# A change to a kernel

A Trainium2 kernel in Tile. Each change is traced through the code before it is run; then its result is given, and at the end why.

## The inputs

From the reference program:

~~~python
D_MODEL = 1024
BATCH = 1
SEQ = 128
DEPTH = 1
DEC_BATCH = 1
DEC_SEQ = 1024
PAST_LEN = 128
GRID_W = 64
N_HEADS_A = 8
DK_A = 64
DV_A = 2 * DK_A
E_A = N_HEADS_A * DV_A
N_HEADS_R = 8
DK_R = 64
DV_R = 2 * DK_R
E_R = N_HEADS_R * DV_R
CHUNK = 128
Q_BLOCK = 128
ROPE_BASE = 10000.0
QA_W = N_HEADS_A * 2 * DK_A
KA_W = N_HEADS_A * 2 * DK_A
VA_W = E_A
ZA_W = E_A
QR_W = N_HEADS_R * DK_R
KR_W = N_HEADS_R * DK_R
VR_W = E_R
ZR_W = E_R
IN_W = QA_W + KA_W + VA_W + ZA_W + QR_W + KR_W + VR_W + ZR_W
IN_SPLITS = (QA_W, QA_W + KA_W, QA_W + KA_W + VA_W, QA_W + KA_W + VA_W + ZA_W,
             QA_W + KA_W + VA_W + ZA_W + QR_W, QA_W + KA_W + VA_W + ZA_W + QR_W + KR_W,
             QA_W + KA_W + VA_W + ZA_W + QR_W + KR_W + VR_W)
DEEPNORM_ALPHA = (2.0 * DEPTH) ** 0.25
DEEPNORM_BETA = (8.0 * DEPTH) ** -0.25
MOD_EPS = 1e-6
LN_EPS = 1e-5
kernel_name = "diff_retention_adaln_prefix_step"
F32 = jnp.float32
_first_inputs = setup_inputs
~~~

The reference program's inputs, by name, type and shape:

~~~text
x_prompt: float32 [1, 128, 1024]
x_sample: float32 [1, 1024, 1024]
cache_attn_k: float32 [1, 1, 128, 8, 128]
cache_attn_v: float32 [1, 1, 128, 8, 128]
state_ret_fwd: float32 [1, 1, 8, 64, 128]
state_ret_bwd: float32 [1, 1, 8, 64, 128]
c: float32 [1, 1024]
c_ctx: float32 [1024]
w_mod: float32 [1, 1024, 3072]
b_mod: float32 [1, 3072]
w_in: float32 [1, 1024, 7168]
lam_params: float32 [1, 4, 64]
subln_g: float32 [1, 128]
ret_decay: float32 [1, 2, 8]
ret_gn_g: float32 [1, 1024]
w_pa: float32 [1, 1024, 1024]
w_pr: float32 [1, 1024, 1024]
w_gate: float32 [1, 1024, 2048]
b_gate: float32 [1, 2048]
w_out: float32 [1, 1024, 1024]
ln_g: float32 [1, 1024]
ln_b: float32 [1, 1024]
~~~

## The kernel

This version passes the check below. Parts that the changes do not touch are left out, as marked.

~~~python
import heapq
import math
from contextlib import ExitStack
import numpy as np
import concourse.bass as bass
import concourse.tile as tile
from concourse import mybir
from concourse._compat import with_exitstack
F32 = mybir.dt.float32
F32R = mybir.dt.float32r
AF = mybir.ActivationFunctionType
ALU = mybir.AluOpType
AX = mybir.AxisListType
PSUM = bass.MemoryType.PSUM
P = 128
D = 1024
KT = D // P
NL = 1024
NT = NL + P
NTILE = NT // P
NH = 8
CW = 384
NC = NT // CW
GRID_W = 64
ROPE_BASE = 10000.0
LAM_INIT = 0.8 - 0.6 * math.exp(-0.3 * 0)
ALPHA = 2.0 ** 0.25
MOD_EPS = 1e-6
LN_EPS = 1e-5
SWAP = [i ^ 1 for i in range(32)]
class Sched:
    LAG = 0.2
    def __init__(self):
        self.t = 0.0
        self.e = {"act": 0.0, "dve": 0.0, "pool": 0.0}
        self.q = []
        self.n = 0
        self.banks = {}
        self.pend = {}
        self.ready = {}
    def op(self, eng, cost, after=None):
        s = max(self.e[eng], self.t + self.LAG if after is None else after)
        self.e[eng] = s + cost
        return self.e[eng] + self.LAG
    def later(self, at, fn, tag=None):
        h = [fn]
        heapq.heappush(self.q, (at, self.n, h))
        self.n += 1
        if tag is not None:
            self.pend.setdefault(tag, []).append(h)
    @staticmethod
    def call(h):
        if h:
            h.pop()()
    def guard(self, tag, bufs):
        h = self.pend.get(tag, [])
        while len(h) >= bufs:
            self.call(h.pop(0))
    def due(self):
        while self.q and self.q[0][0] <= self.t:
            self.call(heapq.heappop(self.q)[2])
    def flush(self):
        while self.q:
            t, _, h = heapq.heappop(self.q)
            if h:
                self.t = max(self.t, t)
                self.call(h)
    def bank(self, tag):
        tok = [None]
        self.banks.setdefault(tag, []).append(tok)
        return tok
    def room(self, tag, bufs):
        h = self.banks.get(tag, [])
        if len(h) < bufs:
            return 0.0
        tok = h[-bufs]
        return lambda: tok[0]
    def spawn(self, gen):
        self.live.insert(0, gen)
    def run(self, streams, until):
        live = self.live = list(streams)
# ... lines 82 to 100 left out
def hybrid_step(ctx: ExitStack, tc: tile.TileContext, I: dict, O: dict):
    nc = tc.nc
    sch = Sched()
    done = {}
    def mm(out, lhsT, rhs, start, stop):
        n = rhs.free_size()
        sch.t += max(n / 2400, 0.107) if lhsT.dtype == F32R else max(n / 600, 0.214)
        nc.tensor.matmul(out, lhsT=lhsT, rhs=rhs, start=start, stop=stop)
    def tpose(out, in_):
        sch.t += 0.107
        nc.tensor.transpose(out, in_, ident)
    def act(out, in_, func=AF.Copy, after=None, **kw):
        nc.scalar.activation(out, in_, func, **kw)
        extra = sum(not isinstance(v, (int, float)) for v in kw.values())
        return sch.op("act", 0.06 + out.free_size() / 1200 + 0.09 * extra, after)
    def v_tt(out, a, b, op, after=None):
        nc.vector.tensor_tensor(out, a, b, op=op)
        return sch.op("dve", 0.07 + out.free_size() / 960, after)
    def v_ts(out, a, s1, s2, op0, op1=None, after=None, fast=False):
        kw = {} if op1 is None else {"op1": op1}
        nc.vector.tensor_scalar(out, a, s1, s2, op0=op0, **kw)
        return sch.op("dve", 0.12 + out.free_size() / (1920 if fast else 960), after)
    def v_stt(out, a, s, b, op0, op1, after=None, **kw):
        nc.vector.scalar_tensor_tensor(out, a, s, b, op0=op0, op1=op1, **kw)
        return sch.op("dve", 0.12 + a.free_size() / 960, after)
    def v_recip(out, a, after=None):
        nc.vector.reciprocal(out, a)
        return sch.op("dve", 0.07 + out.free_size() * 0.00625, after)
    def v_bn(out, a, after=None):
        nc.vector.bn_stats(out, a)
        return sch.op("dve", 0.07 + a.free_size() / 960, after)
    def p_tt(out, a, b, op, after=None):
        nc.gpsimd.tensor_tensor(out, a, b, op=op)
        return sch.op("pool", 0.2 + out.free_size() * (0.17 if op == ALU.pow else 0.00205), after)
    def p_ts(out, a, s1, op0, after=None):
        nc.gpsimd.tensor_scalar(out, a, s1, None, op0=op0)
        return sch.op("pool", 0.2 + out.free_size() * 0.0013, after)
    def hi_of(out, src, after=None):
        return act(out, src, after=after)
    def lo_of(eng, out, src, hi, after=None):
        return (v_tt if eng == "v" else p_tt)(out, src, hi.bitcast(F32), ALU.subtract, after)
    def rstd_of(out, var, eps, after=None):
        f = p_ts(out, var, eps, ALU.add, after)
        return p_tt(out, out, mhalf[:, 0:out.free_size()], ALU.pow, f)
    def dma(out, in_):
        nc.sync.dma_start(out=out, in_=in_)
# ... lines 147 to 157 left out
    const = ctx.enter_context(tc.tile_pool(name="const", bufs=1))
    big = ctx.enter_context(tc.tile_pool(name="big", bufs=1))
    wp = ctx.enter_context(tc.tile_pool(name="wp", bufs=2))
    pz = ctx.enter_context(tc.tile_pool(name="pz", bufs=1))
    PS = {}
    def psum_pool(es, tag, bufs):
        pool = es.enter_context(tc.tile_pool(name="ps_" + tag, bufs=bufs, space=PSUM, reuse_waits="tile"))
        PS[tag] = (pool, bufs)
        sch.banks.pop(tag, None)
    def room(tag):
        return sch.room(tag, PS[tag][1])
    def psum(tag, shape=(P, 512)):
        return PS[tag][0].tile(list(shape), F32, tag=tag, name=tag), sch.bank(tag)
    def room_of(tag):
        r = room(tag)
        return r() if callable(r) else r
    def bank_for_dense():
        dense_tags.append(dense_tags.pop(0))
        return dense_tags[-1]
    def psum_now(tag):
        t, tok = psum(tag)
        tok[0] = 0.0
        return t
# ... lines 181 to 183 left out
    Y = big.tile([P, 2, KT, NT], F32R, name="Y")
    ident = const.tile([P, P], F32, name="ident")
    ones = const.tile([P, 2], F32, name="ones")
    mhalf = const.tile([P, 16], F32, name="mhalf")
    bg = const.tile([P, 16], F32, name="bg")
    bm = const.tile([P, 24], F32, name="bm")
    subg = const.tile([P, 1], F32, name="subg")
    gng = const.tile([P, NH], F32, name="gng")
    nlam = const.tile([P, 1], F32, name="nlam")
    class Job:
        def __init__(self, kind, srcs, rhs, evac, gate=None, pool2=None, pre=None):
            self.kind, self.srcs, self.rhs, self.evac = kind, srcs, rhs, evac
            self.gate, self.pool2, self.pre = gate, pool2, pre
            self.raw, self.hi, self.lo = [], [], []
            self.ready = 0.0
        def load(self):
            for s in self.srcs:
                r = wp.tile([P, 1024], F32, tag="raw", name="raw", bufs=3)
                dma(r, s)
                self.raw.append(r)
        def split(self):
            for i, r in enumerate(self.raw):
                pool = self.pool2 if i else wp
                h = pool.tile([P, 1024], F32R, tag="whi", name="whi")
                l = pool.tile([P, 1024], F32R, tag="wlo", name="wlo")
                f = hi_of(h, r)
                self.ready = lo_of("p", l, r, h, f)
                self.hi.append(h)
                self.lo.append(l)
        def views(self):
            n = KT if self.kind == "W" else 4
            return [[t.rearrange("p (k c) -> p k c", k=n) for t in x] for x in (self.hi, self.lo)]
        def k_step(self, ps, hi, lo, k, cs):
            mm(ps, hi[0][:, k, :], self.rhs()[:, 0, k, cs], k == 0, False)
            mm(ps, hi[0][:, k, :], self.rhs()[:, 1, k, cs], False, False)
            mm(ps, lo[0][:, k, :], self.rhs()[:, 0, k, cs], False, k == KT - 1)
        def run(self):
# ... lines 221 to 236 left out
            else:
                for i in range(NTILE):
                    ts = slice(i * P, (i + 1) * P)
                    tag = bank_for_dense()
                    yield lambda: room_of(tag)
                    ps, tok = psum(tag)
                    for k in range(KT):
                        h, l = hi[k // 4][:, k % 4, :], lo[k // 4][:, k % 4, :]
                        r = self.rhs()
                        mm(ps[:, :256], r[:, 0, k, ts], h, k == 0, False)
                        mm(ps[:, :256], r[:, 0, k, ts], l, False, False)
                        mm(ps[:, :256], r[:, 1, k, ts], h, False, k == KT - 1)
                        if k % 4 == 3 and k < KT - 1:
                            yield 0
                    tok[0] = self.evac(i, ps[:, :256])
                    yield 0
    def dense(nxt, mark):
# ... lines 254 to 256 left out
        ahead.load()
        cur.split()
        while cur is not None:
            if ahead is not None:
                ahead.split()
                after = nxt()
                if after is not None:
# ... lines 264 to 269 left out
            cur, ahead = ahead, after
        done[mark] = True
    def y_of():
        return Y
    def phase_h(first):
        es = ExitStack()
        p0 = es.enter_context(tc.tile_pool(name="p0", bufs=1, reuse_waits="tile"))
        with es:
            xnT = p0.tile([P, KT, NT], F32, name="xnT")
            cond = p0.tile([P, KT, 2], F32, name="cond")
            sc = p0.tile([P, KT, 2], F32, name="sc")
            sh = p0.tile([P, KT, 2], F32, name="sh")
            xt = []
            def p0x(name):
                return p0.tile([P, D], F32, tag="xt", name=name, bufs=6)
            def load_x(i):
                t = p0x("xt")
                dma(t, I["x"][i])
                xt.append(t)
            load_x(0)
            dma(ident, I["ident"])
            dma(cond, I["cond"])
            for i in range(1, 6):
                load_x(i)
            nc.gpsimd.memset(ones, 1.0 / P)
            nc.gpsimd.memset(mhalf, -0.5)
            wm = {}
            def load_wm(j):
                for kind, nm in ((1, "w_scale"), (0, "w_shift")):
                    t = p0.tile([P, KT, P], F32, tag="wm", name="wm", bufs=5)
                    dma(t, I[nm][j] if kind else I[nm][j].rearrange("p (k c) -> p k c", c=P))
                    wm[kind, j] = t
            act(sc, cond, AF.Tanh, scale=0.5)
            v_stt(sc, sc, 1.0, cond, ALU.add, ALU.mult)
            v_ts(sc, sc, 0.5, None, ALU.mult)
            nrm = {}
            def stats(i):
                st = p0.tile([P, 2, 6], F32, tag="st", name="st", bufs=2)
                for g in range(2):
                    v_bn(st[:, g, :], xt[i][:, g * 512:(g + 1) * 512])
                mv = p0.tile([P, 2], F32, tag="mv", name="mv", bufs=3)
                nc.vector.bn_aggr(mv, st)
                rs = p0.tile([P, 2], F32, tag="rs", name="rs", bufs=3)
                rstd_of(rs[:, 0:1], mv[:, 1:2], MOD_EPS)
                nrm[i] = (mv, rs)
            scb = []
            stats(0)
            for i in range(NTILE):
                if i + 1 < NTILE:
                    stats(i + 1)
                mv, rs = nrm.pop(i)
                if i % 2:
                    v_stt(rs[:, 1:2], mv[:, 0:1], -1.0, rs[:, 0:1], ALU.mult, ALU.mult)
                    act(xt[i], xt[i], AF.Identity, scale=rs[:, 0:1], bias=rs[:, 1:2])
                else:
                    v_ts(xt[i], xt[i], mv[:, 0:1], rs[:, 0:1], ALU.subtract, ALU.mult, fast=True)
                for g in range(2):
                    tp = psum_now("tp")
                    for k in range(4):
                        kk = g * 4 + k
                        tpose(tp[:, k * P:(k + 1) * P], xt[i][:, kk * P:(kk + 1) * P])
                    act(xnT[:, g * 4:(g + 1) * 4, i * P:(i + 1) * P],
                        tp.rearrange("p (k c) -> p k c", k=4))
                if i + 6 < NTILE:
                    load_x(i + 6)
                if i == 2:
                    dma(bm, I["b_mod"])
                    load_wm(0)
                    first[0].load()
                    load_wm(1)
                    first[1].load()
                if i in (2, 3):
                    t = p0x("scb")
                    dma(t, I["cond_rows"][i - 2].partition_broadcast(P))
                    scb.append(t)
                if i == 5:
                    first[0].split()
                if i == 6:
                    for r in range(2):
                        th = pz.tile([P, NT], F32, tag="o_sb", name="th", bufs=2)
                        act(th[:, :D], scb[r], AF.Tanh, scale=0.5)
                        v_stt(scb[r], th[:, :D], 1.0, scb[r], ALU.add, ALU.mult)
            first[1].split()
            def mod(j):
                ps = psum_now("tp")
                for k in range(KT):
                    mm(ps[:, 0:2], wm[1, j][:, k, :], sc[:, k, :], k == 0, k == KT - 1)
                m1 = p0.tile([P, 2], F32, tag="mod", name="mod", bufs=2)
                w = wm[0, j].rearrange("p k c -> p (k c)")
                for r in range(2):
                    v_stt(p0x("junk"), w, 0.5, scb[r], ALU.mult, ALU.mult, accum_out=sh[:, j, r:r + 1])
                v_ts(m1, ps[:, 0:2], bm[:, 8 + j:9 + j], 1.0, ALU.add, ALU.add)
                v_ts(sh[:, j, :], sh[:, j, :], bm[:, j:j + 1], None, ALU.add)
                if j + 2 < KT:
                    load_wm(j + 2)
                hf = pz.tile([P, NT], F32, tag="o_sb", name="hf", bufs=2)
                for r, (a, b) in enumerate(((0, NL), (NL, NT))):
                    v_ts(hf[:, a:b], xnT[:, j, a:b], m1[:, r:r + 1], sh[:, j, r:r + 1], ALU.mult, ALU.add, fast=True)
                hi_of(Y[:, 0, j, :], hf)
                lo_of("p", Y[:, 1, j, :], hf, Y[:, 0, j, :])
            acc = [[psum_now(("dn", "dx", "a", "a", "a", "a")[3 * n + c]) for c in range(NC)] for n in range(2)]
            vw = [j.views() for j in first]
            mod(0)
            for k in range(KT):
                if k + 1 < KT:
                    mod(k + 1)
                for n, j in enumerate(first):
                    for c in range(NC):
                        j.k_step(acc[n][c][:, :CW], *vw[n], k, slice(c * CW, (c + 1) * CW))
        return acc
    def phase_a():
        es_ps = ExitStack()
        psum_pool(es_ps, "a", 4)
        psum_pool(es_ps, "dx", 1)
        R = {}
        P_A = {}
        def r_job(nm, p):
            def evac(c, ps):
                if c == 0:
                    R[nm, p] = P_A["pa"].tile([P, NT], F32, tag=nm, name=nm)
                f = act(R[nm, p][:, c * CW:(c + 1) * CW], ps)
                if c == NC - 1:
                    done[nm, p] = f
                return f
            return Job("W", [I["w_" + nm][p]], y_of, evac,
                       gate=lambda: 0.0 if p == 0 or ("core", 2 * p - 1) in done else None)
        def load_small():
            dma(bg, I["b_gate"])
            dma(subg, I["subln_g"])
            dma(gng, I["ret_gn_g"])
            p_ts(bg, bg, 0.5, ALU.mult)
            p_ts(subg, subg, (1.0 - LAM_INIT) * 0.25, ALU.mult)
            p_ts(gng, gng, 0.25, ALU.mult)
        first = [r_job("qr", 0), r_job("kr", 0)]
        acc = phase_h(first)
        es = ExitStack()
        pa = es.enter_context(tc.tile_pool(name="pa", bufs=1, reuse_waits="tile"))
        pw2 = es.enter_context(tc.tile_pool(name="pw2", bufs=1, reuse_waits="tile"))
        P_A["pa"] = pa
        for n, j in enumerate(first):
            for c in range(NC):
                j.evac(c, acc[n][c][:, :CW])
        dense_tags.append("dx")
        rc = pa.tile([P, NL], F32, name="rc")
        rsn = pa.tile([P, NL], F32, name="rsn")
        lg = pa.tile([P, 32], F32, name="lg")
        DT = pa.tile([P, NH, P], F32, name="DT")
        RE = pa.tile([P, 2, P], F32, name="RE")
        kdec = pa.tile([P, 16], F32, name="kdec")
        g128 = pa.tile([P, NH], F32, name="g128")
        def decays():
            rd = I["ret_decay"]
            dec = pa.tile([P, 32], F32, name="dec")
# ... lines 423 to 428 left out
            kx = pa.tile([P, 16], F32, name="kx")
            dma(kx, I["ret_kexp"])
            lp = pa.tile([P, 4, 64], F32, name="lp")
            dma(lp, I["lam_params"].partition_broadcast(P))
            dma(RE, I["ret_const"][:, 4:6])
            cst = pa.tile([P, 4, P], F32, tag="inn", name="cst", bufs=2)
# ... lines 435 to 437 left out
            lpr = pa.tile([P, 2, 64], F32, name="lpr")
            v_tt(lpr, lp[:, 0:4:2, :], lp[:, 1:4:2, :], ALU.mult)
            sm = pa.tile([P, 2], F32, name="lsm")
# ... lines 441 to 443 left out
            y = pa.tile([P, 32], F32, name="y")
# ... lines 445 to 447 left out
            s = pa.tile([P, 32], F32, name="s")
            s2 = pa.tile([P, 32], F32, name="s2")
            acc = pa.tile([P, 32], F32, name="acc")
            yc = pa.tile([P, 32], F32, name="yc")
# ... lines 452 to 461 left out
            big_y = pa.tile([P, 32], mybir.dt.uint32, name="big_y")
            v_ts(big_y, y, 0.5, None, ALU.is_gt)
            ln = pa.tile([P, 32], F32, name="ln")
# ... lines 465 to 472 left out
            for h in range(NH):
                ef = pz.tile([P, CW], F32, tag="tz", name="ef", bufs=2)
                eb = pa.tile([P, CW], F32, tag="rt", name="eb", bufs=2)
# ... lines 476 to 479 left out
                v_tt(DT[:, h, :], ef[:, :P], eb[:, :P], ALU.add)
        def k_parts(dst, hb, lb):
            for m in range(2):
                r, o = slice(m * 64, m * 64 + 64), slice(64 - m * 64, 128 - m * 64)
                dma(dst(r, m), hb[r])
                dma(dst(o, m), lb[r])
        def cache():
            ts = {}
            for n, nm in enumerate(("ck", "cv")):
                ts[nm] = pa.tile([P, NTILE * P], F32, tag=f"KD{n}", name="cache")
                dma(ts[nm][:, :NH * P], I[nm].rearrange("p h c -> p (h c)"))
            yield sch.t + 8.0
            for nm in ("ck", "cv"):
                t = ts[nm][:, :NH * P]
                hh = pa.tile([P, NL], F32, tag="QD", name="ch")
                ll = pa.tile([P, NL], F32, tag="SS", name="cl")
# ... lines 496 to 508 left out
        def qk_job(kind, h):
            k = kind == "k"
            st = {}
            def evac(c, ps):
# ... lines 513 to 515 left out
                if c == 0:
                    st["h"] = pa.tile([P, NT], F32R, tag="qkh", name="qkh")
                    st["l"] = pa.tile([P, NT], F32R, tag="qkl", name="qkl")
                hh, ll = st["h"], st["l"]
                sw = pz.tile([P, CW], F32, tag="tz", name="sw", bufs=2)
                rt = pa.tile([P, CW], F32, tag="rt", name="rt", bufs=2)
# ... lines 522 to 548 left out
        def v_job(p):
            def evac(i, ps):
                hh = pz.tile([P, CW], F32R, tag="goh", name="vh", bufs=2)[:, :256].rearrange("p (h d) -> p h d", h=2)
                ll = pz.tile([P, CW], F32R, tag="gol", name="vl", bufs=2)[:, :256].rearrange("p (h d) -> p h d", h=2)
# ... lines 553 to 555 left out
                if i == NTILE - 1:
                    nv = pa.tile([P, 256], F32, tag="nv", name="nv")
# ... lines 558 to 564 left out
        def vr_job(p):
            def evac(i, ps):
                if i == 0:
                    R["vr", p] = pa.tile([P, NTILE, 256], F32, tag="vr", name="vr")
                f = act(R["vr", p][:, i, :], ps)
                if i == NTILE - 1:
                    done["vr", p] = f
                return f
            return Job("V", [I["w_vr"][p, 0], I["w_vr"][p, 1]], y_of, evac, pool2=pw2)
        GR = ((0, 4), (4, 4), (8, 1))
        NCH = NL // P
        def core():
            yield from decays()
            yield from cache()
            for p in range(4):
                yield lambda: done.get(("vr", p))
                qr, kr, vr = R["qr", p], R["kr", p], R["vr", p]
                RT = pa.tile([P, 2, P], F32, tag="RT", name="RT")
                for d in range(2):
                    rt_f = act(RT[:, d, :], RE[:, d, :], AF.Exp, scale=lg[:, 16 + d * 4 + p:17 + d * 4 + p])
                KD = [pa.tile([P, NTILE, 2, 64], F32, tag=f"KD{e}", name="KD") for e in range(2)]
# ... lines 586 to 596 left out
                for e in range(2):
# ... lines 598 to 600 left out
                    QD = pa.tile([P, NL], F32, tag="QD", name="QD")
# ... lines 602 to 605 left out
                    U = pa.tile([P, NTILE, P], F32, tag="U", name="U")
                    SS = pa.tile([P, NCH, P], F32, tag="SS", name="SS")
# ... lines 608 to 625 left out
                    osb = pa.tile([P, NTILE, P], F32, tag="U", name="osb")
                    stt = pa.tile([P, NTILE, 6], F32, tag="stt", name="stt")
                    mv = pa.tile([P, NTILE, 2], F32, tag="mvr", name="mvr")
                    def inner(g0, gn):
                        ips, tok = psum("a", (P, 4, P))
                        for i in range(gn):
                            ts = slice((g0 + i) * P, (g0 + i + 1) * P)
                            mm(ips[:, i, :], kr[rows, ts], qr[rows, ts], True, True)
                        t = pa.tile([P, 4, P], F32, tag="inn", name="inn", bufs=2)
                        tok[0] = v_tt(t[:, :gn], ips[:, :gn], DT[:, h:h + 1, :].to_broadcast([P, gn, P]), ALU.mult)
                        return g0, gn, t, tok[0]
# ... lines 637 to 662 left out
                    rstd = pa.tile([P, NTILE], F32, tag="rstd", name="rstd")
                    f = rstd_of(rstd, mv[:, :, 1], LN_EPS, f)
                    normed = [None]
                    def norm():
                        for c in range(NTILE):
                            normed[0] = v_ts(osb[:, c, :], osb[:, c, :], mv[:, c, 0:1], rstd[:, c:c + 1],
                                             ALU.subtract, ALU.mult, fast=True)
                    sch.later(f, norm)
                    yield lambda: normed[0]
                    on = pz.tile([P, NT], F32, tag="o_sb", name="on", bufs=2)
# ... lines 673 to 688 left out
        def last_evac(c, ps):
            f = last(c, ps)
            if c == NC - 1:
                done["A"] = True
            return f
# ... lines 694 to 702 left out
    def gate_out(c, ps, o, dst, h):
        cs = slice(c * CW, (c + 1) * CW)
        sch.guard("silu", 1)
        sch.guard("tz", 2)
        tz = pz.tile([P, CW], F32, tag="tz", name="tz", bufs=2)
        hh = pz.tile([P, CW], F32R, tag="goh", name="goh", bufs=2)
# ... lines 709 to 715 left out
        def silu():
            f = v_stt(tz, tz, 1.0, zc, ALU.add, ALU.mult, f2)
            sch.later(p_tt(tz, tz, o, ALU.mult, f), fin, "tz")
        sch.later(f2, silu, "silu")
        def fin():
            ll = pz.tile([P, CW], F32R, tag="gol", name="gol", bufs=2)
            f = hi_of(hh, tz)
            lo_of("p", ll, tz, hh, f)
            dma(dst[0, h, :, cs], hh.bitcast(F32))
            dma(dst[1, h, :, cs], ll.bitcast(F32))
            if c == NC - 1:
                done["gate_out", h, dst is OAd] = True
        return f2
    def phase_b():
        Kt, Vt, Qt, OS, eps = {}, {}, {}, {}, {}
        W = []
        state = {"tp": 0, "fin": 0}
        def load_k(h):
            t = pb.tile([P, 2, 1280], F32R, tag="K", name="K", bufs=2)
            dma(t.bitcast(F32), Kd[h])
            Kt[h] = t
        vseq = [(h, g) for h in range(NH) for g in range(3)]
        def load_v():
            if vseq:
                h, g = vseq.pop(0)
                t = Vt[h, g] = pb.tile([P, 2, 3, P], F32R, tag="V", name="V", bufs=4)
                dma(t.bitcast(F32), Vd[h, :, :, 3 * g:3 * g + 3])
        def load_vp(h):
            t = Vt[h, 3] = pb.tile([P, 2, 1, P], F32R, tag="Vp", name="Vp", bufs=2)
            dma(t.bitcast(F32), Vd[h, :, :, 9:10])
        def load_q(h, c):
            n = 256 if c < 4 else P
            cs = slice(c * 256, c * 256 + n)
            a = pb.tile([P, 2, 256], F32R, tag="QH", name="QH", bufs=2)
            b = pb.tile([P, 256], F32R, tag="QL", name="QL", bufs=2)
            src = Qh[h].rearrange("(m p) t -> p m t", m=2)
            for r in range(2):
                dma(a[r * 64:(r + 1) * 64, :, :n].bitcast(F32), src[:, :, cs])
            dma(b[:, :n].bitcast(F32), Ql[h, :, cs])
            Qt[h, c] = (a, b)
        seq = [(h, c) for h in range(NH) for c in range(5)]
        def softmax_stream():
            n = 0
            yield sch.t + 8.0
            for si, (h, c) in enumerate(seq):
                if c == 0:
                    eps[h] = pb.tile([P, NTILE], F32, tag="eps", name="eps", bufs=3)
# ... lines 763 to 766 left out
                K = Kt[h]
                QH, QL = Qt[h, c]
                lat = c < 4
                w = 1152 if lat else P
                for t in range(2 if lat else 1):
                    yield lambda: 0.0 if state["tp"] >= n - 4 and state["fin"] >= n - 1 else None
                    qs = slice(t * P, (t + 1) * P)
                    E = [pb.tile([P, 1152], F32, tag=f"E{m}", name="E", bufs=5 - 3 * m) for m in range(2)]
                    s = pb.tile([P, 2, 2], F32, tag="s", name="s", bufs=3)
                    mx = pb.tile([P, 2, 2], F32, tag="mx", name="mx", bufs=3)
                    nm = pb.tile([P, 2], F32, tag="nm", name="nm", bufs=3)
                    def fin(E=E, s=s, w=w, e2=eps[h][:, 2 * c + t:2 * c + t + 1]):
                        r = pb.tile([P, 2], F32, tag="r", name="r", bufs=3)
                        if w > P:
                            v_tt(s[:, :, 0], s[:, :, 0], s[:, :, 1], ALU.add)
                        v_recip(r[:, 0:1], s[:, 1, 0:1])
                        v_stt(r[:, 1:2], s[:, 0, 0:1], nlam, r[:, 0:1], ALU.mult, ALU.mult)
                        W.append([E[0], v_stt(E[0][:, :w], E[1][:, :w], r[:, 1:2], E[0][:, :w], ALU.mult, ALU.add)])
                        v_stt(e2, s[:, 0, 0:1], LN_EPS, s[:, 0, 0:1], ALU.mult, ALU.mult)
                        state["fin"] += 1
                    for m in range(2 if lat else 1):
                        if lat:
# ... lines 789 to 804 left out
                            f = sch.op("dve", 0.09)
                            def exps(m=m, S1=S1, S2=S2, tok1=tok1, tok2=tok2, f=f, E=E, s=s, nm=nm, fin=fin):
                                Em = E[m].rearrange("p (b k) -> p b k", b=3)
                                tok2[0] = act(Em[:, 1:3, :], S2[:, :, :CW], AF.Exp, after=f, bias=nm[:, m:m + 1],
                                              accum_out=s[:, m, 1:2])
                                tok1[0] = act(Em[:, 0, :], S1[:, :CW], AF.Exp, after=f, bias=nm[:, m:m + 1],
                                              accum_out=s[:, m, 0:1])
                                if m:
                                    sch.later(tok1[0], fin)
# ... lines 814 to 830 left out
        def rms(h, o_sb, ms):
            yield lambda: ms[1] if len(ms) == 2 else None
            rs = pb.tile([P, NTILE], F32, tag="rs", name="rs", bufs=2)
# ... lines 834 to 838 left out
            rt = pb.tile([NTILE, P], F32, tag="rst", name="rst", bufs=2)
            tok[0] = act(rt, tp[0:NTILE, :P])
            dma(RSd[h], rt)
            for c in range(NC):
                rb = pb.tile([P, CW], F32, tag="rec", name="rb")
# ... lines 844 to 850 left out
        def pv_stream():
            used = 0
            for h in range(NH):
                yield lambda: 0.0 if h < 2 or ("gate_out", h - 2, True) in done else None
                o_sb = pz.tile([P, NT], F32, tag="o_sb", name="o_sb", bufs=2)
                ms = [pb.tile([P, NTILE], F32, tag="ms", name="ms", bufs=2)]
# ... lines 857 to 859 left out
                for c in range(5):
# ... lines 861 to 870 left out
                    def pv(g):
                        for kt, hi, lo in g[0]:
                            V, vk = (Vt[h, kt // 3], kt % 3) if lat else (Vt[h, 3], 0)
                            first, last = kt == tiles[0], kt == tiles[-1]
                            mm(o[:, :n], V[:, 0, vk, :], hi, first, False)
                            mm(o[:, :n], V[:, 0, vk, :], lo, False, False)
                            mm(o[:, :n], V[:, 1, vk, :], hi, False, last)
                            if c == 3 and kt % 3 == 2:
                                load_v()
                    prev = None
                    for g in groups:
# ... lines 882 to 886 left out
                        hi = pb.tile([P, 2, 256], F32R, tag="wTh", name="wTh", bufs=2)
                        lo = pb.tile([P, 2, 256], F32R, tag="wTl", name="wTl", bufs=2)
                        m = len(g)
                        f = hi_of(hi[:, :m, :n], tp[:, :m, :n])
                        def low(lo=lo[:, :m, :n], tp=tp[:, :m, :n], hi=hi[:, :m, :n], f=f, tok=tok):
                            tok[0] = lo_of("v", lo, tp, hi, f)
                        sch.later(f, low)
# ... lines 894 to 909 left out
                    sq = pb.tile([P, 256], F32, tag="sq", name="sq", bufs=2)
                    act(sq[:, :n], o[:, :n], AF.Square)
                    otok[0] = act(o_sb[:, cs], o[:, :n], scale=subg)
                    def post(sq=sq, c=c, nq=nq, ms=ms, f=otok[0]):
                        yield f
                        yield room("tp")
                        sp, tok = psum("tp")
                        for q in range(nq):
                            mm(sp[:, 2 * q:2 * q + 2], sq[:, q * P:(q + 1) * P], ones, True, True)
                        tok[0] = v_ts(ms[0][:, 2 * c:2 * c + nq], sp[:, 0:2 * nq:2], 1.0, None, ALU.mult)
                        if c == 4:
                            ms.append(tok[0])
# ... lines 922 to 924 left out
        def z_job(h):
            def evac(c, ps):
                return gate_out(c, ps, OS[h][:, c * CW:(c + 1) * CW], OAd, h)
            return Job("W", [I["w_za"][h]], y_of, evac, gate=lambda: done.get(("attn", h)))
        def zr_job(h):
            t = {}
            def pre(c):
                t[c] = pz.tile([P, CW], F32, tag="gt", name="gt", bufs=2)
                dma(t[c], ONd[h, :, c * CW:(c + 1) * CW])
            def evac(c, ps):
                return gate_out(c, ps, t[c], ORd, h)
            return Job("W", [I["w_zr"][h]], y_of, evac, pre=pre)
        def g_job(j):
            def evac(c, ps):
                t = pz.tile([P, CW], F32, tag="gt", name="gt", bufs=2)
                f = act(t, ps, AF.Tanh, scale=0.5, bias=bg[:, j:j + 1])
                dma(Gd[j, :, c * CW:(c + 1) * CW], t)
                return f
            return Job("W", [I["w_gate"][j]], y_of, evac)
        D_ = {}
        def merge_in(kind, j, c):
# ... lines 946 to 952 left out
            g = pz.tile([P, CW], F32, tag="gt", name="gt", bufs=2)
# ... lines 954 to 956 left out
            else:
                m = pz.tile([P, CW], F32, tag="tz", name="tz", bufs=2)
                dma(m, Td[j, :, cs])
                D_[kind, j, c] = g, m
        def pr_job(j):
            def pre(c):
                merge_in(0, j, c)
                if c:
                    dma(Y[:, c - 1, j, :].bitcast(F32), OAd[c - 1, j])
            def evac(c, ps):
                t = D_[0, j, c]
                f = v_stt(t, t, 1.0, ps, ALU.add, ALU.mult)
                dma(Td[j, :, c * CW:(c + 1) * CW], t)
                merge_in(0, j, c + 1)
                return f
            return Job("W", [I["w_pr"][j]], lambda: D_["X"], evac, pre=pre)
        def w_out_load(n):
            if n in (3, 4):
                r = D_["pd"].tile([P, D], F32, tag="y", name="wo", bufs=2)
            else:
                r = wp.tile([P, 1024], F32, tag="raw", name="raw", bufs=3)
            dma(r, I["w_out"][n // 4, n % 4])
            D_["wo", n] = r
        def w_out_split(n):
            g, k2 = divmod(n, 4)
            r3 = D_.pop(("wo", n)).rearrange("p (k c) -> p k c", k=2)
            hs = Y[:, 0, 2 * k2:2 * k2 + 2, g * 512:(g + 1) * 512]
            ls = Y[:, 1, 2 * k2:2 * k2 + 2, g * 512:(g + 1) * 512]
            f = hi_of(hs, r3)
            lo_of("v" if n % 2 else "p", ls, r3, hs, f)
        def pa_job(j):
            def pre(c):
                merge_in(1, j, c)
                if j == KT - 1 and c == 0:
                    for n in range(5):
                        w_out_load(n)
            def evac(c, ps):
                X = D_["X"]
# ... lines 995 to 1035 left out
        pb = es.enter_context(tc.tile_pool(name="pb", bufs=1, reuse_waits="tile"))
# ... lines 1037 to 1042 left out
        for _ in range(4):
# ... lines 1044 to 1047 left out
        pd = es_d.enter_context(tc.tile_pool(name="pd", bufs=1, reuse_waits="tile"))
        D_["pd"] = pd
        X = D_["X"] = pd.tile([P, 2, KT, NT], F32R, name="X")
# ... lines 1051 to 1053 left out
        def x_loads():
            for k in range(KT):
                yield lambda: 0.0 if ("gate_out", k, False) in done else None
                for s in range(2):
                    dma(X[:, s, k, :].bitcast(F32), ORd[s, k])
                yield sch.t + 4.5
        def ada_gate():
            yield lambda: 0.0 if ("gate_out", NH - 1, True) in done else None
            yield sch.t + 5.0
            scb = [pz.tile([P, NT], F32, tag="o_sb", name="o_sb", bufs=2) for _ in range(2)]
            junk = pd.tile([P, D], F32, tag="gl", name="junk", bufs=1)
# ... lines 1065 to 1070 left out
            gc = pd.tile([P, 2, KT], F32, name="gc")
            for j in range(KT):
                w = pd.tile([P, D], F32, tag="y", name="gw", bufs=2)
# ... lines 1074 to 1084 left out
            gt = pd.tile([16, P], F32, name="gtr")
            tok[0] = act(gt, tp[0:16, :P])
            dma(gated, gt)
            gl = D_["gl"] = pd.tile([P, D], F32, tag="gl", name="gl", bufs=1)
            dma(gl, gated[0:8].rearrange("t d -> (t d)").partition_broadcast(P))
            for nm in ("ln_g", "ln_b"):
                t = D_[nm] = pz.tile([P, NT], F32, tag="o_sb", name="o_sb", bufs=2)
# ... lines 1092 to 1097 left out
        def out_stream():
            for i in range(NTILE):
                ts = slice(i * P, (i + 1) * P)
                sch.guard("y", 2)
                y = pd.tile([P, D], F32, tag="y", name="y", bufs=2)
                xt = wp.tile([P, 1024], F32, tag="raw", name="raw", bufs=3)
                dma(xt, I["x"][i])
                gl = D_["gl"]
                if i == NTILE - 1:
                    gl = wp.tile([P, 1024], F32, tag="raw", name="raw", bufs=3)
                    dma(gl, gated[8:16].rearrange("t d -> (t d)").partition_broadcast(P))
                st = pd.tile([P, 2, 6], F32, tag="st", name="st", bufs=2)
# ... lines 1110 to 1122 left out
                mv = pd.tile([P, 2], F32, tag="mv", name="mv", bufs=2)
                nc.vector.bn_aggr(mv, st)
                rs = pd.tile([P, 1], F32, tag="rs", name="rs", bufs=2)
                f = rstd_of(rs, mv[:, 1:2], LN_EPS, f + 0.1)
                def fin(i=i, y=y, mv=mv, rs=rs):
                    for g in range(2):
                        gs = slice(g * 512, (g + 1) * 512)
                        v_stt(y[:, gs], y[:, gs], mv[:, 0:1], lng[:, gs], ALU.subtract, ALU.mult)
                        v_stt(y[:, gs], y[:, gs], rs, lnb[:, gs], ALU.mult, ALU.add)
                        dma(O["y"][i, :, gs], y[:, gs])
# ... lines 1133 to 1143 left out
        for _ in b:
            pass
def _constants():
    f = np.float32
    n_freq = 16
    inv = (f(ROPE_BASE) ** (-np.arange(n_freq, dtype=f) / f(n_freq))).astype(f)
    n = np.arange(NL)
    ang = np.concatenate([(n // GRID_W).astype(f)[:, None] * inv, (n % GRID_W).astype(f)[:, None] * inv], axis=-1)
    cos, sin = np.cos(ang).astype(f), np.sin(ang).astype(f)
    pair = (np.arange(P) % 64) // 2
    sign = np.where(np.arange(P) % 2 == 0, -1.0, 1.0).astype(f)
    rope_c = np.ascontiguousarray(cos[:, pair].T)
    rope_s = np.ascontiguousarray(sin[:, pair].T * sign[:, None])
    j, i = np.arange(P)[:, None], np.arange(P)[None, :]
    tab = np.zeros((P, 6, P), f)
    tab[:, 0] = np.maximum(i - j, 0)
    tab[:, 1] = np.maximum(j - i, 0)
    tab[:, 2] = (i >= j) * 0.125
    tab[:, 3] = (j >= i) * 0.125
    tab[:, 4] = i + 1
    tab[:, 5] = P - i
    kexp = np.zeros((P, 16), f)
    kexp[:, :8] = (P - 1 - np.arange(P))[:, None]
    kexp[:, 8:] = np.arange(P)[:, None]
    return {"rope_c": rope_c, "rope_s": rope_s, "ident": np.eye(P, dtype=f), "ret_const": tab, "ret_kexp": kexp}
def _cols(w):
    n = w.shape[1] // P
    return w.reshape(KT, P, n, P).transpose(2, 1, 0, 3).reshape(n, P, KT * P)
def _rows(w, width, per):
    g = w.shape[1] // width
    return w.reshape(KT // per, per, P, g, width).transpose(3, 0, 2, 1, 4).reshape(g, KT // per, P, per * width)
def _col(v):
    return v.reshape(-1, P).T
def _layout(a):
    w_in = a["w_in"][0]
    names = (("qa", 1024), ("ka", 1024), ("va", 1024), ("za", 1024), ("qr", 512), ("kr", 512), ("vr", 1024), ("zr", 1024))
    out, off = {}, 0
    for nm, n in names:
        w = w_in[:, off:off + n]
        off += n
        out["w_" + nm] = _rows(w, 256, 4) if nm in ("va", "vr") else _cols(w)
    out["x"] = np.concatenate([a["x_sample"][0], a["x_prompt"][0]], axis=0).reshape(NTILE, P, D)
    out["cond"] = np.stack([a["c"][0], a["c_ctx"]]).reshape(2, KT, P).transpose(2, 1, 0)
    wm = a["w_mod"][0]
    out["w_scale"] = _cols(wm[:, D:2 * D]).reshape(8, P, KT, P)
    out["w_shift"] = wm[:, :D].T.reshape(8, P, D)
    out["w_adag"] = wm[:, 2 * D:].T.reshape(8, P, D)
    out["b_mod"] = _col(a["b_mod"][0])
    out["cond_rows"] = np.stack([a["c"][0], a["c_ctx"]])
    out["ck"] = a["cache_attn_k"][0, 0].transpose(2, 1, 0)
    out["cv"] = a["cache_attn_v"][0, 0]
    out["s0"] = np.concatenate([a["state_ret_fwd"][0, 0], a["state_ret_bwd"][0, 0]], axis=1)
    out["lam_params"] = a["lam_params"][0]
    out["subln_g"] = a["subln_g"][0].reshape(P, 1)
    out["ret_decay"] = a["ret_decay"][0]
    out["ret_gn_g"] = _col(a["ret_gn_g"][0])
    out["w_pa"] = _cols(a["w_pa"][0])
    out["w_pr"] = _cols(a["w_pr"][0])
    out["w_gate"] = _cols(a["w_gate"][0])
    out["b_gate"] = _col(a["b_gate"][0])
    out["w_out"] = _rows(a["w_out"][0], 512, 2)
# ... lines 1205 to 1208 left out
_OUTS = {"y": (NTILE, P, D), "nk": (NH, P, P), "nv": (P, D), "st": (NH, P, P)}
def kernel(**inputs):
# ... lines 1211 to 1213 left out
    from concourse.bass_utils import run_bass_kernel_spmd as _run
    nc = _bacc.Bacc("TRN2", target_bir_lowering=False, num_devices=1)
    arrays, ins, outs = {}, {}, {}
    for name, a in _layout({k: np.asarray(v) for k, v in inputs.items()}).items():
        a = np.ascontiguousarray(a)
        arrays[f"in_{name}"] = a
        ins[name] = nc.dram_tensor(f"in_{name}", a.shape, _mybir.dt.from_np(a.dtype), kind="ExternalInput").ap()
    for name, shape in _OUTS.items():
        outs[name] = nc.dram_tensor(f"out_{name}", shape, _mybir.dt.float32, kind="ExternalOutput").ap()
    with _tile.TileContext(nc) as tc:
        hybrid_step(tc, ins, outs)
    r = _run(nc, [arrays], core_ids=[0]).results[0]
    y = r["out_y"].reshape(NT, D)
    nk = r["out_nk"].transpose(2, 0, 1).reshape(1, 1, P, NH, P)
    nv = r["out_nv"].reshape(1, 1, P, NH, P)
    st = r["out_st"]
    return (
        np.ascontiguousarray(y[NL:]).reshape(1, P, D),
        np.ascontiguousarray(y[:NL]).reshape(1, NL, D),
        np.ascontiguousarray(nk),
# ... lines 1234 to 1238 left out
~~~

## The check

Each version is built for the chip and then run in the instruction-level simulator with its race detector on. The run must end, and the outputs must be finite and agree with the reference within bounds. A version can fail by a data race, a semaphore race, a deadlock, NaN or inf, wrong values, a read of memory that it has not written, or a refusal by the build. The simulator fills memory that was never written with NaN and refuses most reads of bytes that still belong to an earlier tile. Tile gives a tile its slot at its first write; tiles of one tag take their slots in the order in which the code first writes them, while other ready work may be reordered; a deadlock over slots is found when the kernel is built.

## Change 1, to the kernel above

~~~diff
--- before.py
+++ after.py
@@ -279,26 +279,32 @@
             cond = p0.tile([P, KT, 2], F32, name="cond")
             sc = p0.tile([P, KT, 2], F32, name="sc")
             sh = p0.tile([P, KT, 2], F32, name="sh")
+            m1 = p0.tile([P, KT, 2], F32, name="m1")
             xt = []
             def p0x(name):
-                return p0.tile([P, D], F32, tag="xt", name=name, bufs=6)
+                return p0.tile([P, D], F32, tag="xt", name=name, bufs=4)
             def load_x(i):
                 t = p0x("xt")
                 dma(t, I["x"][i])
                 xt.append(t)
+            wm = {}
+            def load_wm(kind, j):
+                t = wm[kind, j] = p0.tile([P, D], F32, tag="wm", name="wm", bufs=4)
+                dma(t, I["w_scale" if kind else "w_shift"][j])
+            scb = [p0.tile([P, D], F32, tag="scb", name="scb", bufs=2) for _ in range(2)]
             load_x(0)
             dma(ident, I["ident"])
             dma(cond, I["cond"])
-            for i in range(1, 6):
-                load_x(i)
+            load_x(1)
+            load_x(2)
+            load_wm(1, 0)
+            load_x(3)
+            load_wm(1, 1)
+            for r in range(2):
+                dma(scb[r], I["cond_rows"][r].partition_broadcast(P))
+            dma(bm, I["b_mod"])
             nc.gpsimd.memset(ones, 1.0 / P)
             nc.gpsimd.memset(mhalf, -0.5)
-            wm = {}
-            def load_wm(j):
-                for kind, nm in ((1, "w_scale"), (0, "w_shift")):
-                    t = p0.tile([P, KT, P], F32, tag="wm", name="wm", bufs=5)
-                    dma(t, I[nm][j] if kind else I[nm][j].rearrange("p (k c) -> p k c", c=P))
-                    wm[kind, j] = t
             act(sc, cond, AF.Tanh, scale=0.5)
             v_stt(sc, sc, 1.0, cond, ALU.add, ALU.mult)
             v_ts(sc, sc, 0.5, None, ALU.mult)
@@ -312,7 +318,15 @@
                 rs = p0.tile([P, 2], F32, tag="rs", name="rs", bufs=3)
                 rstd_of(rs[:, 0:1], mv[:, 1:2], MOD_EPS)
                 nrm[i] = (mv, rs)
-            scb = []
+            scale_ps = [psum_now("a") for _ in range(2)]
+            def scale(k):
+                for g in range(2):
+                    mm(scale_ps[g][0:2, :], sc[:, k, :], wm[1, k][:, g * 512:(g + 1) * 512], k == 0, k == KT - 1)
+                if k + 4 < KT:
+                    load_wm(1, k + 4)
+                else:
+                    load_wm(0, k - 4)
+            junk = p0.tile([P, D], F32, name="junk")
             stats(0)
             for i in range(NTILE):
                 if i + 1 < NTILE:
@@ -330,52 +344,60 @@
                         tpose(tp[:, k * P:(k + 1) * P], xt[i][:, kk * P:(kk + 1) * P])
                     act(xnT[:, g * 4:(g + 1) * 4, i * P:(i + 1) * P],
                         tp.rearrange("p (k c) -> p k c", k=4))
-                if i + 6 < NTILE:
-                    load_x(i + 6)
-                if i == 2:
-                    dma(bm, I["b_mod"])
-                    load_wm(0)
+                if i + 4 < NTILE:
+                    load_x(i + 4)
+                if i < 2:
+                    load_wm(1, i + 2)
+                else:
+                    scale(i - 2)
+                if i == 6:
                     first[0].load()
-                    load_wm(1)
+                if i == 7:
                     first[1].load()
-                if i in (2, 3):
-                    t = p0x("scb")
-                    dma(t, I["cond_rows"][i - 2].partition_broadcast(P))
-                    scb.append(t)
                 if i == 5:
-                    first[0].split()
-                if i == 6:
                     for r in range(2):
                         th = pz.tile([P, NT], F32, tag="o_sb", name="th", bufs=2)
                         act(th[:, :D], scb[r], AF.Tanh, scale=0.5)
                         v_stt(scb[r], th[:, :D], 1.0, scb[r], ALU.add, ALU.mult)
-            first[1].split()
+            scale(KT - 1)
+            rows = p0.tile([2, D], F32, name="rows")
+            for g in range(2):
+                act(rows[:, g * 512:(g + 1) * 512], scale_ps[g][0:2, :])
+            first[0].split()
+            tp = psum_now("tp")
+            for j in range(KT):
+                nc.tensor.transpose(tp[:, 2 * j:2 * j + 2], rows[:, j * P:(j + 1) * P], ident[0:2, 0:2])
+                sch.t += 0.107
+            v_stt(m1, tp[:, 0:16].rearrange("p (j r) -> p j r", r=2), 1.0,
+                  bm[:, 8:16].rearrange("p (j o) -> p j o", o=1).to_broadcast([P, KT, 2]), ALU.add, ALU.add)
             def mod(j):
-                ps = psum_now("tp")
-                for k in range(KT):
-                    mm(ps[:, 0:2], wm[1, j][:, k, :], sc[:, k, :], k == 0, k == KT - 1)
-                m1 = p0.tile([P, 2], F32, tag="mod", name="mod", bufs=2)
-                w = wm[0, j].rearrange("p k c -> p (k c)")
                 for r in range(2):
-                    v_stt(p0x("junk"), w, 0.5, scb[r], ALU.mult, ALU.mult, accum_out=sh[:, j, r:r + 1])
-                v_ts(m1, ps[:, 0:2], bm[:, 8 + j:9 + j], 1.0, ALU.add, ALU.add)
+                    v_stt(junk, wm[0, j], 0.5, scb[r], ALU.mult, ALU.mult, accum_out=sh[:, j, r:r + 1])
                 v_ts(sh[:, j, :], sh[:, j, :], bm[:, j:j + 1], None, ALU.add)
-                if j + 2 < KT:
-                    load_wm(j + 2)
+                if j + 4 < KT:
+                    load_wm(0, j + 4)
                 hf = pz.tile([P, NT], F32, tag="o_sb", name="hf", bufs=2)
                 for r, (a, b) in enumerate(((0, NL), (NL, NT))):
-                    v_ts(hf[:, a:b], xnT[:, j, a:b], m1[:, r:r + 1], sh[:, j, r:r + 1], ALU.mult, ALU.add, fast=True)
+                    act(hf[:, a:b], xnT[:, j, a:b], AF.Identity, scale=m1[:, j, r:r + 1], bias=sh[:, j, r:r + 1])
                 hi_of(Y[:, 0, j, :], hf)
                 lo_of("p", Y[:, 1, j, :], hf, Y[:, 0, j, :])
+                if j == 0:
+                    first[1].split()
             acc = [[psum_now(("dn", "dx", "a", "a", "a", "a")[3 * n + c]) for c in range(NC)] for n in range(2)]
+            mod(0)
             vw = [j.views() for j in first]
-            mod(0)
             for k in range(KT):
                 if k + 1 < KT:
                     mod(k + 1)
-                for n, j in enumerate(first):
-                    for c in range(NC):
-                        j.k_step(acc[n][c][:, :CW], *vw[n], k, slice(c * CW, (c + 1) * CW))
+                for part in range(2):
+                    for n, (hi, lo) in enumerate(vw):
+                        for c in range(NC):
+                            ps, cs = acc[n][c][:, :CW], slice(c * CW, (c + 1) * CW)
+                            if part == 0:
+                                mm(ps, hi[0][:, k, :], Y[:, 0, k, cs], k == 0, False)
+                                mm(ps, lo[0][:, k, :], Y[:, 0, k, cs], False, False)
+                            else:
+                                mm(ps, hi[0][:, k, :], Y[:, 1, k, cs], False, k == KT - 1)
         return acc
     def phase_a():
         es_ps = ExitStack()
@@ -1185,7 +1207,7 @@
     out["x"] = np.concatenate([a["x_sample"][0], a["x_prompt"][0]], axis=0).reshape(NTILE, P, D)
     out["cond"] = np.stack([a["c"][0], a["c_ctx"]]).reshape(2, KT, P).transpose(2, 1, 0)
     wm = a["w_mod"][0]
-    out["w_scale"] = _cols(wm[:, D:2 * D]).reshape(8, P, KT, P)
+    out["w_scale"] = wm[:, D:2 * D].reshape(8, P, D)
     out["w_shift"] = wm[:, :D].T.reshape(8, P, D)
     out["w_adag"] = wm[:, 2 * D:].T.reshape(8, P, D)
     out["b_mod"] = _col(a["b_mod"][0])
~~~

### Trace

1. The diff, hunk by hunk.
   - Tiles: `m1` becomes one `[P, KT, 2]` tile. Tag `xt` goes from 6 to 4 slots and no longer serves `scb` or `junk`. Tag `wm` goes from 5 to 4 slots. `scb` gets its own tag with 2 slots.
   - Early DMAs: `x` 0..3, `wm[1,0]`, `wm[1,1]`, both `scb`, and `bm`.
   - New `scale_ps` (two PSUM tiles of tag `a`), `scale(k)` and `junk`.
   - Tile loop: `load_x(i + 4)`, then `load_wm(1, i + 2)` or `scale(i - 2)`; the raw loads move to i = 6 and 7; tanh moves to i = 5.
   - After the loop: `scale(7)`, `rows`, `first[0].split()`, eight small transposes, `m1`.
   - `mod(j)`: scale matmuls gone; `hf` moves from VectorE to ScalarE; `first[1].split()` sits inside `mod(0)`.
   - The accumulation is reordered into two parts.
   - `_layout`: `w_scale` becomes plain row blocks.

2. Slots of `xt`: NT = 1152, so NTILE = 9. Tiles 0..3 are loaded first. At trip i, `stats(i + 1)` needs `xt[i+1]`, and by then loads up to i+3 have been issued. At i = 0, `load_x(4)` takes the slot of `xt[0]`, whose last readers are the eight transposes written just above it. At i = 4, `load_x(8)` takes the slot of `xt[4]`, also after its transposes. At i = 5, `i + 4 < NTILE` is false. Nine tiles are loaded in all, and no load waits on later work.

3. Slots of `wm`: the load order is (1,0),(1,1), then (1,2) at i = 0 and (1,3) at i = 1, which fills four slots. `scale(0)` at i = 2 reads (1,0) and then loads (1,4) into that slot. `scale(3)` loads (1,7); `scale(4)` loads (0,0); `scale(6)` runs at i = 8; `scale(7)` runs after the loop and loads (0,3). `mod(0)` reads (0,0) twice and then loads (0,4); `mod(3)` loads (0,7); `mod(4)` loads none. Each load follows the last reader of the tile four before it. Could the single sync queue close a cycle? Each waiting DMA waits for PE or VectorE work whose inputs were queued earlier: `load_x(4)` waits on transposes of `xt[0]`, which need `ident`, queued second. No cycle forms.

4. `scale(k)`: `mm(scale_ps[g][0:2, :], sc[:, k, :], wm[1, k][:, g * 512:(g + 1) * 512], ...)`. The stationary operand is [128, 2], the moving one [128, 512], the output [2, 512] fp32, which is exactly 2 KiB. The contraction runs over row k*128+p. `cond` is `reshape(2, KT, P).transpose(2, 1, 0)`, so `sc[p,k,r]` is that row; `reshape(8, P, D)` puts the same row at `w_scale[k,p]`. The values match.
   Do transposes interleaved with these open groups disturb them? The Trainium skill's PSUM page says a first matmul clears the written bits of its own 2 KiB bank and quadrants. The two groups have a tile, hence a bank, each, and the other transposes write `tp` tiles. The sums survive.

5. Banks of `a`: `psum_pool(es_ps, "a", 4)`. `scale_ps` takes two, and `acc` asks for four more (list indices 2 to 5). Two fit at once; the other two reuse the banks of `scale_ps`. Is that a slot deadlock? The last readers are the two `act(rows[...], scale_ps[g][0:2, :])`, written before any `acc` matmul, and they need only `scale(7)`. The banks come free, and each `acc` group begins with `k == 0` as start. `psum_now` only sets tokens to 0.0.

6. `rows` and `m1`: `rows` [2, 1024] is written in full by two activations of 512. Each transpose has in_ `[2, 128]`, identity `ident[0:2, 0:2]`, and out `[128, 2]` at columns 2j, 2j+1. Together they fill columns 0..15, all that is read. None accumulates, so bit clearing among them is harmless. `m1 = (tp + 1) + bm[:, 8 + j]` has one PSUM and one SBUF tensor input, within the one-PSUM-input rule on that page. The broadcast gives [P, 8, 2] on both sides. `bm` columns 8..15 hold the scale bias, and its DMA is now earlier. This equals the old `ps + bm + 1`.

7. `scb` and shift: both `scb` tiles are filled by DMA before the loop, and tanh with the in-place product happens at i = 5. `mod` reads `wm[0, j]`, `[P, D]`, the same bytes the old rearranged tile flattened to. `junk` is written twice per `mod` by VectorE only and never read; `accum_out` lands in `sh[:, j, r]`, and the bias is added after both. Nothing here reads unwritten bytes.

8. `hf` on ScalarE: `act(..., AF.Identity, scale=m1[:, j, r:r + 1], bias=sh[:, j, r:r + 1])` computes scale * in + bias, as the ScalarE page gives it, with [P, 1] pointers. Ranges 0..1024 and 1024..1152 cover all 1152 columns before `hi_of`. The cross-engine waits on `m1` and `sh` come from tracked tile accesses.

9. Splits: `first[0].load()` at i = 6 precedes its split after the loop; `first[1].load()` at i = 7 precedes the split in `mod(0)`. Is `vw` taken before `first[1].hi` exists? `mod(0)` now stands before `vw = ...`, so both lists have an entry. Each job has one source, so two of three `raw` slots and both `whi`/`wlo` slots are used.

10. Accumulation: for each k, part 0 adds hi·Y0 and lo·Y0 for all six groups, then part 1 adds hi·Y1. Start is only at k = 0 on the first matmul; stop is at k = 7 on part 1, the last. These are the same three products as `k_step`, in six separate tiles. `mod(k + 1)` has written Y one step ahead; at k = 7 no `mod(8)` is called.

11. Space: p0 before had xt 24576 + wm 20480 = 45056. Now xt 16384 + wm 16384 + scb 8192 + junk 4096 + rows 4096 = 49152, growth about 4 KiB. The other visible bytes: Y 73728, xnT 36864, wp 28672 (raw 12288, whi 8192, wlo 8192), pz 21504 (`o_sb` 9216, `tz`, `goh`, `gol`, `gt` 3072 each), small p0 tiles about 576, const about 864. The sum is 211360. The SBUF page puts usable space at about 208 KiB, so about 1,400 bytes remain. `pa` and `pw2` open after p0 closes. Unprinted lines (gate_out and others) could hold further pz tags, so this total is not fully closed; the printed lines fit.

12. Weighing: operands, index ranges, slot orders and the moved reads all close. The riskiest new access is `acc` reusing the two `scale_ps` banks, closed by the `act(rows[...])` reads written before it. The residual risk is the tight SBUF sum. The forecast is a pass, with refusal for space as the main alternative.

Verdict before the run: it passes the check (chance of passing: 82 in 100).

### Result

The version passed the check.

## Why change 1 passed

A near version deadlocked:

~~~text
DeadlockException: Deadlock detected!
Tile scb_132 (needed by I-300, InstDMACopy from kernel.py::147) is waiting for a slot of tag 'scb' (without tag= or offset=, a tile's tag is its name) of pool 'p0' (bufs=1); all of that tag's slots are held by scb_131.
If the tiles on a line above must be live at the same time, raise bufs= for their tag or give some of them another tag.
  line 1247, in kernel: with _tile.TileContext(nc) as tc:
~~~

From that version to this one (the hunks that bear on the fault; 2 others are left out):

~~~diff
--- before.py
+++ after.py
@@ -293,13 +292,16 @@
                 t = wm[kind, j] = p0.tile([P, D], F32, tag="wm", name="wm", bufs=4)
                 dma(t, I["w_scale" if kind else "w_shift"][j])
+            scb = [p0.tile([P, D], F32, tag="scb", name="scb", bufs=2) for _ in range(2)]
             load_x(0)
             dma(ident, I["ident"])
             dma(cond, I["cond"])
             load_x(1)
-            dma(bm, I["b_mod"])
             load_x(2)
             load_wm(1, 0)
             load_x(3)
             load_wm(1, 1)
+            for r in range(2):
+                dma(scb[r], I["cond_rows"][r].partition_broadcast(P))
+            dma(bm, I["b_mod"])
             nc.gpsimd.memset(ones, 1.0 / P)
             nc.gpsimd.memset(mhalf, -0.5)
@@ -317,20 +319,12 @@
                 rstd_of(rs[:, 0:1], mv[:, 1:2], MOD_EPS)
                 nrm[i] = (mv, rs)
-            def times_cond(w, dst, b, one):
-                ps = psum_now("tp")
-                w = w.rearrange("p (k c) -> p k c", c=P)
-                for k in range(KT):
-                    mm(ps[:, 0:2], w[:, k, :], sc[:, k, :], k == 0, k == KT - 1)
-                if one:
-                    v_ts(dst, ps[:, 0:2], b, 1.0, ALU.add, ALU.add)
+            scale_ps = [psum_now("a") for _ in range(2)]
+            def scale(k):
+                for g in range(2):
+                    mm(scale_ps[g][0:2, :], sc[:, k, :], wm[1, k][:, g * 512:(g + 1) * 512], k == 0, k == KT - 1)
+                if k + 4 < KT:
+                    load_wm(1, k + 4)
                 else:
-                    v_ts(dst, ps[:, 0:2], b, None, ALU.add)
-            def scale(j):
-                times_cond(wm[1, j], m1[:, j, :], bm[:, 8 + j:9 + j], True)
-                if j + 4 < KT:
-                    load_wm(1, j + 4)
-                else:
-                    load_wm(0, j - 4)
-            scb = [p0.tile([P, D], F32, name="scb") for _ in range(2)]
+                    load_wm(0, k - 4)
             junk = p0.tile([P, D], F32, name="junk")
             stats(0)
@@ -353,39 +347,44 @@
                 if i + 4 < NTILE:
                     load_x(i + 4)
-                if 0 <= i < 2:
+                if i < 2:
                     load_wm(1, i + 2)
-                if i >= 2:
+                else:
                     scale(i - 2)
-                if i == 4:
+                if i == 6:
+                    first[0].load()
+                if i == 7:
+                    first[1].load()
+                if i == 5:
                     for r in range(2):
-                        dma(scb[r], I["cond_rows"][r].partition_broadcast(P))
-                    first[0].load()
-                if i == 5:
-                    first[1].load()
+                        th = pz.tile([P, NT], F32, tag="o_sb", name="th", bufs=2)
+                        act(th[:, :D], scb[r], AF.Tanh, scale=0.5)
+                        v_stt(scb[r], th[:, :D], 1.0, scb[r], ALU.add, ALU.mult)
             scale(KT - 1)
-            for r in range(2):
-                th = pz.tile([P, NT], F32, tag="o_sb", name="th", bufs=2)
-                act(th[:, :D], scb[r], AF.Tanh, scale=0.5)
-                v_stt(scb[r], th[:, :D], 1.0, scb[r], ALU.add, ALU.mult)
+            rows = p0.tile([2, D], F32, name="rows")
+            for g in range(2):
+                act(rows[:, g * 512:(g + 1) * 512], scale_ps[g][0:2, :])
             first[0].split()
-            first[1].split()
+            tp = psum_now("tp")
+            for j in range(KT):
+                nc.tensor.transpose(tp[:, 2 * j:2 * j + 2], rows[:, j * P:(j + 1) * P], ident[0:2, 0:2])
+                sch.t += 0.107
+            v_stt(m1, tp[:, 0:16].rearrange("p (j r) -> p j r", r=2), 1.0,
+                  bm[:, 8:16].rearrange("p (j o) -> p j o", o=1).to_broadcast([P, KT, 2]), ALU.add, ALU.add)
             def mod(j):
-                w = wm[0, j]
-                if j in SHIFT_PE:
-                    times_cond(w, sh[:, j, :], bm[:, j:j + 1], False)
-                else:
-                    for r in range(2):
-                        v_stt(junk, w, 0.5, scb[r], ALU.mult, ALU.mult, accum_out=sh[:, j, r:r + 1])
-                    v_ts(sh[:, j, :], sh[:, j, :], bm[:, j:j + 1], None, ALU.add)
+                for r in range(2):
+                    v_stt(junk, wm[0, j], 0.5, scb[r], ALU.mult, ALU.mult, accum_out=sh[:, j, r:r + 1])
+                v_ts(sh[:, j, :], sh[:, j, :], bm[:, j:j + 1], None, ALU.add)
                 if j + 4 < KT:
                     load_wm(0, j + 4)
                 hf = pz.tile([P, NT], F32, tag="o_sb", name="hf", bufs=2)
                 for r, (a, b) in enumerate(((0, NL), (NL, NT))):
-                    v_ts(hf[:, a:b], xnT[:, j, a:b], m1[:, j, r:r + 1], sh[:, j, r:r + 1], ALU.mult, ALU.add, fast=True)
+                    act(hf[:, a:b], xnT[:, j, a:b], AF.Identity, scale=m1[:, j, r:r + 1], bias=sh[:, j, r:r + 1])
                 hi_of(Y[:, 0, j, :], hf)
                 lo_of("p", Y[:, 1, j, :], hf, Y[:, 0, j, :])
+                if j == 0:
+                    first[1].split()
             acc = [[psum_now(("dn", "dx", "a", "a", "a", "a")[3 * n + c]) for c in range(NC)] for n in range(2)]
+            mod(0)
             vw = [j.views() for j in first]
-            mod(0)
             for k in range(KT):
                 if k + 1 < KT:
~~~

The place that could most easily break is the pair of `scb` tiles. Both stay live through the whole phase: each `mod(j)` reads `scb[0]` and then `scb[1]` in `v_stt(junk, wm[0, j], 0.5, scb[r], ...)`, up to `mod(7)`. One slot therefore cannot serve both.

The line that holds is `scb = [p0.tile([P, D], F32, tag="scb", name="scb", bufs=2) for _ in range(2)]`. In the near version it was `p0.tile([P, D], F32, name="scb")` in pool `p0` with `bufs=1`. The message says that a tile's tag is its name, so both tiles shared one slot. `scb_132` (likely `scb[1]`, filled by its `partition_broadcast` DMA) waited for the slot of `scb_131` (likely `scb[0]`). That slot is released only after the last reader of `scb[0]`, in the last `mod(j)` there whose `j` is not in `SHIFT_PE` (its value is not printed). Work written before that reader, beginning with the tanh of `scb[1]`, already needs `scb[1]`, so the wait closes on itself.

The deciding rule, that tiles of one tag live together need as many slots, comes from the message. The kernel before the change kept them in tag `xt` with `bufs=6`. The earlier DMA position is not what cures it: early DMAs with one slot would still wait on the same readers (not run).

On a chip. No chip run of this version is shown, and a pass in the simulator leaves that open.

The trace in hindsight. Steps 1 and 7 hold the deciding facts: step 1 records that `scb` has "its own tag with 2 slots", and step 7 that both tiles are filled by DMA before the loop and updated in place at i = 5. The trace never asked whether one slot would deadlock, and step 12 named the `acc` bank reuse as riskiest instead. Recounted, the `xt` and `wm` slot orders, the banks of tag `a`, and the space sum (211360 bytes, about 1,400 left of about 208 KiB) agree with the printed code. Step 11 rested partly on left-out lines, as it says; the pass settles that the build found room, and that the `scale_ps` banks come free for `acc`.

To carry over. When tiles made in a list or loop move from a shared tag to their own, count how many are live at once up to the last reader and compare that with `bufs` of the tag, remembering that an omitted tag is the name and an omitted `bufs` is the pool's.
